# Two-layer residual trunk: differential attention with convolution, forgetting attention, squared-ReLU MLPs

A Trainium2 kernel in Tile, and a series of changes to it. Each change is traced through the code, then its result is given.

The kernel carries 256 tokens of width 2048 through two residual layers: differential attention beside a gated causal convolution, then forgetting attention, each followed by a squared-ReLU MLP. Weights stream by DMA into `raw` tiles and are split by ScalarE and VectorE into an F32R high part `wh` and low part `wl`; TensorE adds three products per term in PSUM. In `gemm_pair` an "S" pair uses seven combined block products and a "C" pair plain products, over four `acc` and four `tp` banks. Generators in `pending` are interleaved with the GEMMs by `step()`, and closures in `late` are issued by `flush()` before new accumulators are taken. Each tag has a fixed number of slots, and generated semaphores order the conflicting readers and writers of a tile, except two TensorE instructions, which keep queue order only, and every reuse of a slot.

## The inputs

The reference program's inputs, by name, type and shape:

~~~text
x: float32 [1, 256, 2048]
norm1_g: float32 [2, 2048]
norm2_g: float32 [2, 2048]
hyb_w_in: float32 [1, 2048, 6144]
hyb_conv_w: float32 [1, 3, 1024]
hyb_dq_g: float32 [1, 64]
hyb_dk_g: float32 [1, 64]
hyb_lq1: float32 [1, 64]
hyb_lk1: float32 [1, 64]
hyb_lq2: float32 [1, 64]
hyb_lk2: float32 [1, 64]
hyb_subln_g: float32 [1, 128]
hyb_w_out: float32 [1, 2048, 2048]
fox_w_in: float32 [1, 2048, 6160]
fox_b_f: float32 [1, 16]
fox_q_g: float32 [1, 128]
fox_k_g: float32 [1, 128]
fox_w_out: float32 [1, 2048, 2048]
mlp_w1: float32 [2, 2048, 8192]
mlp_w2: float32 [2, 8192, 2048]
~~~

## The kernel

This version passes the check below.

~~~python
import math
from contextlib import ExitStack
import concourse.bass as bass
import concourse.tile as tile
from concourse import mybir
from concourse._compat import with_exitstack
F32 = mybir.dt.float32
F32R = mybir.dt.float32r
AF = mybir.ActivationFunctionType
ALU = mybir.AluOpType
AX = mybir.AxisListType
PSUM = bass.MemoryType.PSUM
DRAM = bass.MemoryType.DRAM
P = 128
D = 2048
KT = D // P
CW = 512
NCH = D // CW
EPS = 1e-6
NEG = -1e30
@with_exitstack
def trunk_kernel(
    ctx: ExitStack,
    tc: tile.TileContext,
    x, norm1_g, norm2_g, hyb_w_in, hyb_conv_w, hyb_dq_g, hyb_dk_g,
    hyb_lq1, hyb_lk1, hyb_lq2, hyb_lk2, hyb_subln_g, hyb_w_out,
    fox_w_in, fox_b_f, fox_q_g, fox_k_g, fox_w_out, mlp_w1, mlp_w2, eye,
    out,
):
    nc = tc.nc
    const = ctx.enter_context(tc.tile_pool(name="const", bufs=1))
    resid = ctx.enter_context(tc.tile_pool(name="resid", bufs=1))
    actp = ctx.enter_context(tc.tile_pool(name="actp", bufs=9))
    wraw = ctx.enter_context(tc.tile_pool(name="wraw", bufs=3))
    wspl = ctx.enter_context(tc.tile_pool(name="wspl", bufs=3))
    qkv = ctx.enter_context(tc.tile_pool(name="qkv", bufs=2))
    work = ctx.enter_context(tc.tile_pool(name="work", bufs=2))
    small = ctx.enter_context(tc.tile_pool(name="small", bufs=2))
    dram = ctx.enter_context(tc.tile_pool(name="dram", bufs=1, space=DRAM))
    accp = ctx.enter_context(tc.tile_pool(name="accp", bufs=4, space=PSUM))
    tpp = ctx.enter_context(tc.tile_pool(name="tpp", bufs=4, space=PSUM))
    xall = resid.tile([P, NCH, 2, CW], F32, name="xr")
    xr = [xall[:, n] for n in range(NCH)]
    xv = x[0].rearrange("(t p) d -> p t d", p=P)
    ident = const.tile([P, P], F32, name="ident")
    nc.scalar.dma_start(ident, eye)
    grow = work.tile([P, 2 * P], F32, name="y")[:32, :P]
    nc.sync.dma_start(grow, norm1_g.rearrange("l (k p) -> (l k) p", p=P))
    for t in range(2):
        nc.sync.dma_start(xr[0][:, t, :], xv[:, t, 0:CW])
    nc.scalar.preload_act_table_set("natural_log_exp_and_others")
    g1 = const.tile([P, 32], F32, name="g1")
    ps = tpp.tile([P, CW], F32, name="tp")
    nc.tensor.transpose(ps[:, :32], grow, ident[:32, :32])
    nc.scalar.copy(g1, ps[:, :32])
    NROW = 61
    sv = const.tile([P, NROW], F32, name="sv")
    def gcol(which, l, kt):
        c = l * KT + kt
        return g1[:, c:c + 1] if which == 0 else sv[:, c:c + 1]
    pending = []
    late = []
    def flush():
        while late:
            late.pop(0)()
    def step():
        while pending:
            try:
                next(pending[0])
                return True
            except StopIteration:
                pending.pop(0)
        return False
    def until(done):
        while not done():
            assert step()
    def rsqrt(out_t, ss, inv_n, n):
        v = small.tile([P, n], F32, name=f"rv{n}")
        nc.vector.tensor_scalar(v, ss, inv_n, EPS, ALU.mult, ALU.add)
        y = small.tile([P, n], F32, name=f"ry{n}")
        nc.scalar.activation(y, v, AF.Ln)
        nc.scalar.activation(y, y, AF.Exp, scale=-0.5)
        t = small.tile([P, n], F32, name=f"rt{n}")
        nc.vector.tensor_tensor(t, y, y, ALU.mult)
        nc.vector.scalar_tensor_tensor(t, t, -0.5, v, ALU.mult, ALU.mult)
        nc.vector.scalar_tensor_tensor(out_t, t, 1.5, y, ALU.add, ALU.mult)
    class ActT:
        def __init__(self, row):
            self.row = row
            self.left = 4
            self.both = actp.tile([P, 4, 2, 2 * P], F32R, name="act")
            self.hi = self.both[:, :, 0, :]
            self.lo = self.both[:, :, 1, :]
        def split(self, sel, src, scalar, n):
            hi, lo = self.hi[sel], self.lo[sel]
            if scalar is None:
                nc.scalar.copy(hi, src)
                nc.vector.tensor_tensor(lo, src, hi.bitcast(F32), ALU.subtract)
            else:
                nc.scalar.activation(hi, src, AF.Copy, scale=scalar)
                nc.vector.scalar_tensor_tensor(lo, src, scalar, hi.bitcast(F32), ALU.mult, ALU.subtract)
            self.left -= n
    def split_w(src, shape=(4, CW), parts=1):
        n = src.shape[1]
        wh = wspl.tile([P, *shape], F32R, name="wh")[:, :n]
        wl = wspl.tile([P, *shape], F32R, name="wl")[:, :n]
        for i in range(parts):
            s = slice(i * n // parts, (i + 1) * n // parts)
            nc.scalar.copy(wh[:, s], src[:, s])
            nc.vector.tensor_tensor(wl[:, s], src[:, s], wh[:, s].bitcast(F32), ALU.subtract)
        return wh, wl
    def gemm(acts, w, c0, first=False):
        acc = []
        total = 4 * len(acts)
        i = 0
        for ai, a in enumerate(acts):
            raw = wraw.tile([P, 4, CW], F32, name="raw")
            src = w[a.row:a.row + CW, c0:c0 + CW].rearrange("(k p) n -> p k n", p=P)
            if first and ai == 0:
                for h in range(2):
                    nc.sync.dma_start(raw[:, 2 * h:2 * h + 2, :], src[:, 2 * h:2 * h + 2, :])
            else:
                nc.sync.dma_start(raw, src)
            wh, wl = split_w(raw, parts=2 if first else 1)
            if i == 0:
                flush()
                acc += [accp.tile([P, CW], F32, name="acc") for _ in range(2)]
            until(lambda: a.left <= 0)
            for h in range(2):
                for t in range(2):
                    ts = slice(t * P, (t + 1) * P)
                    for k in (2 * h, 2 * h + 1):
                        st, sp = i + k == 0, i + k == total - 1
                        nc.tensor.matmul(acc[t], a.hi[:, k, ts], wh[:, k, :], start=st, stop=False)
                        nc.tensor.matmul(acc[t], a.hi[:, k, ts], wl[:, k, :], start=False, stop=False)
                        nc.tensor.matmul(acc[t], a.lo[:, k, ts], wh[:, k, :], start=False, stop=sp)
                step()
            i += 4
        return acc
    class Norm:
        def __init__(self, which, l):
            self.which, self.l = which, l
            self.ss = small.tile([P, 2, NCH], F32, name="nss", bufs=3)
            self.acts = [ActT(n * CW) for n in range(NCH)]
            self.rstd = None
        def chunk(self, n):
            a = self.acts[n]
            for j in range(4):
                ps = tpp.tile([P, CW], F32, name="tp")
                for t in range(2):
                    nc.tensor.transpose(ps[:, t * P:(t + 1) * P], xr[n][:, t, j * P:(j + 1) * P], ident)
                a.split((slice(None), j), ps[:, :2 * P], gcol(self.which, self.l, 4 * n + j), 1)
                if j == 1:
                    yield
            for t in range(2):
                junk = work.tile([P, CW], F32, name="junk")
                nc.scalar.activation(junk, xr[n][:, t, :], AF.Square, accum_out=self.ss[:, t, n:n + 1])
            if n == NCH - 1:
                s = small.tile([P, 2], F32, name="nsum")
                nc.vector.tensor_reduce(s, self.ss, AX.X, ALU.add)
                self.rstd = small.tile([P, 2], F32, name="rstd", bufs=3)
                rsqrt(self.rstd, s, 1.0 / D, 2)
            yield
        def finish(self):
            until(lambda: self.rstd is not None)
        def r(self, t):
            self.finish()
            return self.rstd[:, t:t + 1]
    qk_tile = []
    def proj(nm, w, c0, name, first=False):
        acc = gemm(nm.acts, w, c0, first)
        if name == "q":
            qk_tile.append(qkv.tile([P, 4, CW], F32, name="qk"))
        o = qkv.tile([P, 2, CW], F32, name="v") if name == "v" else \
            qk_tile[-1][:, (0 if name == "q" else 2):(2 if name == "q" else 4), :]
        for t in range(2):
            nc.scalar.activation(o[:, t, :], acc[t], AF.Copy, scale=nm.r(t))
        return o
    lam_init = 0.8 - 0.6 * math.exp(-0.3 * 0)
    gains = const.tile([P, 3], F32, name="gains")
    mask = const.tile([P, 3 * P], F32, name="mask")
    ones = const.tile([P, P], F32, name="ones")
    triu = const.tile([P, P], F32, name="triu")
    nlam = const.tile([P, 1], F32, name="nlam")
    bfb = const.tile([P, 16], F32, name="bfb")
    GP = 16 * 32 + 96
    gw = const.tile([P, KT, 16], F32, name="gw")
    gws = const.tile([P, GP], F32R, name="gws")
    def setup():
        rows = work.tile([P, 2 * P], F32, name="y")[:, :P]
        lv = work.tile([P, 12 * P], F32, name="ob", bufs=1)[:, :2 * P].rearrange("p (v d) -> p v d", v=4)
        nc.scalar.dma_start(rows[0:32], norm2_g.rearrange("l (k p) -> (l k) p", p=P))
        nc.scalar.dma_start(rows[32:56], hyb_conv_w[0].rearrange("w (k p) -> (w k) p", p=P))
        for c in range(0, P, 64):
            nc.scalar.dma_start(rows[56:57, c:c + 64], hyb_dq_g)
            nc.scalar.dma_start(rows[57:58, c:c + 64], hyb_dk_g)
        nc.scalar.dma_start(rows[58:59], hyb_subln_g)
        nc.scalar.dma_start(rows[59:60], fox_q_g)
        nc.scalar.dma_start(rows[60:61], fox_k_g)
        for i, v in enumerate((hyb_lq1, hyb_lk1, hyb_lq2, hyb_lk2)):
            nc.scalar.dma_start(lv[:, i, :], v.broadcast_to([P, 64]))
        nc.scalar.dma_start(bfb, fox_b_f.broadcast_to([P, 16]))
        nc.scalar.dma_start(gw, fox_w_in[0, :, 3 * D:3 * D + 16].rearrange("(k p) n -> p k n", p=P))
        nc.gpsimd.memset(mask, 0.0)
        for b in (0, 2):
            nc.gpsimd.affine_select(
                out=mask[:, b * P:(b + 1) * P], in_=mask[:, b * P:(b + 1) * P], pattern=[[-1, P]],
                compare_op=ALU.is_ge, fill=NEG, base=0, channel_multiplier=1)
        nc.gpsimd.memset(ones, 1.0)
        nc.gpsimd.affine_select(
            out=triu, in_=ones, pattern=[[1, P]], compare_op=ALU.is_ge, fill=0.0, base=0,
            channel_multiplier=-1)
        yield
        yield
        ps = tpp.tile([P, CW], F32, name="tp")
        nc.tensor.transpose(ps[:, :NROW], rows[:NROW, :], ident[:NROW, :NROW])
        nc.vector.tensor_copy(sv, ps[:, :NROW])
        nc.vector.scalar_tensor_tensor(gains[:, 0:1], sv[:, 56:57], 64.0 ** -0.5, sv[:, 57:58], ALU.mult, ALU.mult)
        nc.vector.scalar_tensor_tensor(gains[:, 1:2], sv[:, 59:60], 128.0 ** -0.5, sv[:, 60:61], ALU.mult, ALU.mult)
        nc.vector.tensor_scalar(gains[:, 2:3], sv[:, 58:59], 1.0 - lam_init, None, ALU.mult)
        yield
        lp = work.tile([P, 2, P], F32, name="y")[:, :, :64]
        nc.vector.tensor_tensor(lp, lv[:, 0::2, :], lv[:, 1::2, :], ALU.mult)
        ls = small.tile([P, 2], F32, name="ls", bufs=1)
        nc.vector.tensor_reduce(ls, lp, AX.X, ALU.add)
        nc.scalar.activation(ls, ls, AF.Exp)
        nc.vector.tensor_tensor(nlam, ls[:, 1:2], ls[:, 0:1], ALU.subtract)
        nc.vector.tensor_scalar(nlam, nlam, -lam_init, None, ALU.add)
        yield
    def head_norm(tiles, hd):
        g = CW // hd
        m = len(tiles) * 2 * g
        ss = small.tile([P, m], F32, name=f"hss{m}")
        for i, q in enumerate(tiles):
            for t in range(2):
                sq = work.tile([P, CW], F32, name="junk")
                nc.scalar.activation(sq, q[:, t, :], AF.Square)
                nc.vector.tensor_reduce(
                    ss[:, (2 * i + t) * g:(2 * i + t + 1) * g],
                    sq.rearrange("p (h d) -> p h d", d=hd), AX.X, ALU.add)
            yield
        rs = small.tile([P, m], F32, name=f"hrs{m}")
        rsqrt(rs, ss, 1.0 / hd, m)
        for i, q in enumerate(tiles):
            for t in range(2):
                v = q[:, t, :].rearrange("p (h d) -> p h d", d=hd)
                s = rs[:, (2 * i + t) * g:(2 * i + t + 1) * g]
                nc.vector.tensor_tensor(v, v, s.unsqueeze(2).broadcast_to([P, g, hd]), ALU.mult)
        yield
    def qk_transposed(q, k, h, gain):
        ps = tpp.tile([P, CW], F32, name="tp")
        hs = slice(h * P, (h + 1) * P)
        for i, s in enumerate((q, k)):
            for t in range(2):
                o = (2 * i + t) * P
                nc.tensor.transpose(ps[:, o:o + P], s[:, t, hs], ident)
        qk = work.tile([P, 2, 2 * P], F32, name="qkT")
        nc.scalar.activation(qk[:, 0, :], ps[:, :2 * P], AF.Copy, scale=gain)
        nc.vector.tensor_copy(qk[:, 1, :], ps[:, 2 * P:])
        return qk
    SEG = (slice(0, P), slice(P, 3 * P))
    def prob_transposed(p):
        ps = tpp.tile([P, CW], F32, name="tp")
        for b in range(3):
            nc.tensor.transpose(ps[:, b * P:(b + 1) * P], p[:, b * P:(b + 1) * P], ident)
        pT = work.tile([P, 3 * P], F32, name="pT")
        nc.scalar.copy(pT, ps[:, :3 * P])
        return pT
    STAGES = [("T", 0), ("S", 0), ("T", 1), ("S", 1), ("P", 0), ("T", 2), ("A", 0), ("S", 2),
              ("P", 1), ("T", 3), ("A", 1), ("S", 3), ("P", 2), ("A", 2), ("P", 3), ("A", 3)]
    def diff_attention(q, k, v, a):
        yield from head_norm((q, k), 64)
        o = work.tile([P, 12 * P], F32, name="ob", bufs=1)[:, :2 * CW].rearrange("p (t d) -> p t d", t=2)
        qk, pr, pT = {}, {}, {}
        for stage, h in STAGES:
            hs = slice(h * P, (h + 1) * P)
            if stage == "T":
                qk[h] = qk_transposed(q, k, h, gains[:, 0:1])
            elif stage == "S":
                s = work.tile([P, 2, 3 * P], F32, name="s")
                for m in range(2):
                    ms = slice(64 * m, 64 * m + 64)
                    ps = tpp.tile([P, CW], F32, name="tp")
                    nc.tensor.matmul(ps[:, 0:P], qk[h][ms, 0, 0:P], qk[h][ms, 1, 0:P], start=True, stop=True)
                    nc.tensor.matmul(
                        ps[:, P:3 * P], qk[h][ms, 0, P:2 * P], qk[h][ms, 1, :], start=True, stop=True)
                    nc.vector.tensor_tensor(s[:, m, :], ps[:, :3 * P], mask, ALU.add)
                mx = small.tile([P, 2, 2], F32, name="mx")
                rs = small.tile([P, 2, 2], F32, name="rs")
                for t in range(2):
                    nc.vector.tensor_reduce(mx[:, t, :], s[:, :, SEG[t]], AX.X, ALU.max, negate=True)
                for t in range(2):
                    for m in range(2):
                        nc.scalar.activation(
                            s[:, m, SEG[t]], s[:, m, SEG[t]], AF.Exp, bias=mx[:, t, m:m + 1],
                            accum_out=rs[:, t, m:m + 1])
                ri = small.tile([P, 2, 2], F32, name="ri")
                nc.vector.reciprocal(ri, rs)
                nc.vector.tensor_scalar(ri[:, :, 1], ri[:, :, 1], nlam, None, ALU.mult)
                for t in range(2):
                    nc.vector.tensor_scalar(s[:, 1, SEG[t]], s[:, 1, SEG[t]], ri[:, t, 1:2], None, ALU.mult)
                    nc.vector.scalar_tensor_tensor(
                        s[:, 0, SEG[t]], s[:, 0, SEG[t]], ri[:, t, 0:1], s[:, 1, SEG[t]], ALU.mult, ALU.add)
                pr[h] = s[:, 0, :]
            elif stage == "P":
                pT[h] = prob_transposed(pr[h])
            else:
                po = tpp.tile([P, CW], F32, name="tp")
                nc.tensor.matmul(po[:, 0:P], pT[h][:, 0:P], v[:, 0, hs], start=True, stop=True)
                nc.tensor.matmul(po[:, P:2 * P], pT[h][:, P:2 * P], v[:, 0, hs], start=True, stop=False)
                nc.tensor.matmul(po[:, P:2 * P], pT[h][:, 2 * P:3 * P], v[:, 1, hs], start=False, stop=True)
                nc.scalar.copy(o[:, :, hs], po[:, :2 * P].rearrange("p (t d) -> p t d", t=2))
            yield
        yield from head_norm((o,), P)
        for h in range(0, 4, 2):
            ps = tpp.tile([P, CW], F32, name="tp")
            for j in range(2):
                for t in range(2):
                    c = (2 * j + t) * P
                    nc.tensor.transpose(ps[:, c:c + P], o[:, t, (h + j) * P:(h + j + 1) * P], ident)
            a.split((slice(None), slice(h, h + 2)), ps.rearrange("p (k t) -> p k t", k=2), gains[:, 2:3], 2)
            yield
    def conv_mixer(c, u, b, half, a):
        for t in range(2):
            nc.vector.tensor_tensor(c[:, t, :], c[:, t, :], u[:, t, :], ALU.mult)
        yield
        for j in range(4):
            js = slice(j * P, (j + 1) * P)
            ps = tpp.tile([P, CW], F32, name="tp")
            for i, s in enumerate((c, b)):
                for t in range(2):
                    o = (2 * i + t) * P
                    nc.tensor.transpose(ps[:, o:o + P], s[:, t, js], ident)
            z = work.tile([P, 2 * P + 2], F32, name="z")
            nc.vector.memset(z[:, 0:2], 0.0)
            nc.scalar.copy(z[:, 2:], ps[:, :2 * P])
            def wcol(w):
                i = 32 + w * 8 + half * 4 + j
                return sv[:, i:i + 1]
            y = work.tile([P, 2 * P], F32, name="y")
            nc.vector.tensor_scalar(y, z[:, 0:2 * P], wcol(0), None, ALU.mult)
            nc.vector.scalar_tensor_tensor(y, z[:, 1:2 * P + 1], wcol(1), y, ALU.mult, ALU.add)
            nc.vector.scalar_tensor_tensor(y, z[:, 2:2 * P + 2], wcol(2), y, ALU.mult, ALU.add)
            nc.vector.tensor_tensor(y, ps[:, 2 * P:], y, ALU.mult)
            a.split((slice(None), j), y, None, 1)
            yield
    fc = const.tile([P, 2, 16], F32, name="fc")
    fcd = dram.tile([16, 2 * P], F32, name="fcd")
    def forget_gates(nm):
        wv = gws[:, :KT * 32].rearrange("p (k n) -> p k n", n=32)
        nc.scalar.copy(gws[:, KT * 32:], ones[:, :96])
        nc.scalar.copy(wv[:, :, 0:16], gw)
        nc.vector.tensor_tensor(wv[:, :, 16:32], gw, wv[:, :, 0:16].bitcast(F32), ALU.subtract)
        yield
        acc = tpp.tile([P, CW], F32, name="tp")
        for kt in range(KT):
            a = nm.acts[kt // 4]
            lw = gws[:, kt * 32:kt * 32 + P]
            nc.tensor.matmul(acc[:, :2 * P], lw, a.hi[:, kt % 4, :], start=kt == 0, stop=False)
            nc.tensor.matmul(acc[:, :2 * P], lw, a.lo[:, kt % 4, :], start=False, stop=kt == KT - 1)
            if kt % 8 == 7:
                yield
        ft = work.tile([P, 2 * P], F32, name="y")[:32, :]
        nc.vector.tensor_copy(ft, acc[:32, :2 * P])
        yield
        ps = tpp.tile([P, CW], F32, name="tp")
        for t in range(2):
            nc.tensor.transpose(ps[:, t * 32:(t + 1) * 32], ft[:, t * P:(t + 1) * P], ident[:32, :32])
        f = small.tile([P, 2, 32], F32, name="ff", bufs=1)
        nc.vector.tensor_copy(f, ps[:, :64].rearrange("p (t h) -> p t h", t=2))
        nm.finish()
        z = small.tile([P, 2, 16], F32, name="fz", bufs=1)
        nc.vector.tensor_tensor(z, f[:, :, 0:16], f[:, :, 16:32], ALU.add)
        for t in range(2):
            nc.vector.scalar_tensor_tensor(z[:, t, :], z[:, t, :], nm.r(t), bfb, ALU.mult, ALU.add)
        e = small.tile([P, 2, 16], F32, name="fe", bufs=1)
        u = small.tile([P, 2, 16], F32, name="fu", bufs=1)
        d = small.tile([P, 2, 16], F32, name="fd", bufs=1)
        nc.vector.tensor_scalar(e, z, -1.0, None, ALU.mult)
        nc.vector.tensor_tensor(e, e, z, ALU.min)
        nc.scalar.activation(e, e, AF.Exp)
        nc.vector.tensor_scalar(u, e, 1.0, None, ALU.add)
        nc.vector.scalar_tensor_tensor(d, u, -1.0, e, ALU.add, ALU.subtract)
        r = small.tile([P, 2, 16], F32, name="fr", bufs=1)
        nc.vector.reciprocal(r, u)
        nc.vector.tensor_tensor(d, d, r, ALU.mult)
        nc.scalar.activation(u, u, AF.Ln)
        nc.vector.tensor_tensor(u, u, d, ALU.subtract)
        lf = small.tile([P, 2, 16], F32, name="flf", bufs=1)
        nc.vector.scalar_tensor_tensor(lf, z, 0.0, u, ALU.min, ALU.subtract)
        yield
        yield
        yield
        ps = tpp.tile([P, CW], F32, name="tp")
        nc.tensor.matmul(ps[:, 0:16], triu, lf[:, 0, :], start=True, stop=True)
        nc.tensor.matmul(ps[:, 16:32], ones, lf[:, 0, :], start=True, stop=False)
        nc.tensor.matmul(ps[:, 16:32], triu, lf[:, 1, :], start=False, stop=True)
        nc.vector.tensor_copy(fc, ps[:, :32].rearrange("p (t h) -> p t h", t=2))
        yield
        ps = tpp.tile([P, CW], F32, name="tp")
        for t in range(2):
            nc.tensor.transpose(ps[:16, t * P:(t + 1) * P], fc[:, t, :], ident)
        ct = work.tile([P, 2 * P], F32, name="y")[:16, :]
        nc.vector.tensor_scalar(ct, ps[:16, :2 * P], -1.0, None, ALU.mult)
        nc.scalar.dma_start(fcd, ct)
        yield
    def fox_attention(q, k, v, g, a):
        bias = work.tile([P, 12 * P], F32, name="ob", bufs=1).rearrange("p (h b t) -> p h b t", h=4, b=3)
        src = fcd[4 * g:4 * g + 4, :].unsqueeze(0)
        nc.scalar.dma_start(bias[:, :, 0, :], src[:, :, 0:P].broadcast_to([P, 4, P]))
        nc.scalar.dma_start(
            bias[:, :, 1:3, :].rearrange("p h b t -> p h (b t)"), src.broadcast_to([P, 4, 2 * P]))
        tri = mask[:, 0:P].unsqueeze(1).broadcast_to([P, 4, P])
        for b in (0, 2):
            nc.gpsimd.tensor_tensor(bias[:, :, b, :], bias[:, :, b, :], tri, ALU.add)
        bv = bias.rearrange("p h b t -> p h (b t)")
        yield from head_norm((q, k), P)
        qk, pr, pT = {}, {}, {}
        for stage, h in STAGES:
            hs = slice(h * P, (h + 1) * P)
            if stage == "T":
                qk[h] = qk_transposed(q, k, h, gains[:, 1:2])
            elif stage == "S":
                ps = tpp.tile([P, CW], F32, name="tp")
                nc.tensor.matmul(ps[:, 0:P], qk[h][:, 0, 0:P], qk[h][:, 1, 0:P], start=True, stop=True)
                nc.tensor.matmul(ps[:, P:3 * P], qk[h][:, 0, P:2 * P], qk[h][:, 1, :], start=True, stop=True)
                s = work.tile([P, 2, 3 * P], F32, name="s")[:, 0, :]
                mx = small.tile([P, 2], F32, name="fmx")
                rs = small.tile([P, 2], F32, name="frs")
                for t in range(2):
                    nc.vector.scalar_tensor_tensor(
                        s[:, SEG[t]], bv[:, h, SEG[t]], fc[:, t, 4 * g + h:4 * g + h + 1], ps[:, SEG[t]],
                        ALU.add, ALU.add)
                    nc.vector.tensor_reduce(mx[:, t:t + 1], s[:, SEG[t]], AX.X, ALU.max, negate=True)
                    nc.scalar.activation(
                        s[:, SEG[t]], s[:, SEG[t]], AF.Exp, bias=mx[:, t:t + 1], accum_out=rs[:, t:t + 1])
                ri = small.tile([P, 2], F32, name="fri")
                nc.vector.reciprocal(ri, rs)
                for t in range(2):
                    nc.vector.tensor_scalar(s[:, SEG[t]], s[:, SEG[t]], ri[:, t:t + 1], None, ALU.mult)
                pr[h] = s
            elif stage == "P":
                pT[h] = prob_transposed(pr[h])
            else:
                po = tpp.tile([P, CW], F32, name="tp")
                nc.tensor.matmul(po[:, 0:2 * P], v[:, 0, hs], pT[h][:, 0:2 * P], start=True, stop=False)
                nc.tensor.matmul(po[:, P:2 * P], v[:, 1, hs], pT[h][:, 2 * P:3 * P], start=False, stop=True)
                a.split((slice(None), h), po[:, :2 * P], None, 1)
            yield
    def out_proj(acts, w, nxt):
        for part in (acts[:-1], acts[-1:]):
            for n in range(NCH):
                acc = gemm(part, w, n * CW)
                for t in range(2):
                    nc.vector.tensor_tensor(xr[n][:, t, :], acc[t], xr[n][:, t, :], ALU.add)
                if len(part) == 1:
                    pending.append(nxt.chunk(n))
    def gemm_t(acts, w, c0):
        acc = []
        for c in range(2):
            raw = wraw.tile([P, 8, 2 * P], F32, name="raw")
            r0 = c * 8 * P
            nc.sync.dma_start(raw, w[r0:r0 + 8 * P, c0:c0 + 2 * P].rearrange("(k p) n -> p k n", p=P))
            wh, wl = split_w(raw, (8, 2 * P))
            if c == 0:
                flush()
                acc += [accp.tile([P, CW], F32, name="acc") for _ in range(2)]
            for h in range(2):
                a = acts[2 * c + h]
                until(lambda: a.left <= 0)
                for f in range(2):
                    fs = slice(f * P, (f + 1) * P)
                    for k in range(4):
                        st = c + h + k == 0
                        nc.tensor.matmul(
                            acc[f], wh[:, 4 * h + k, fs], a.both[:, k, :, :].rearrange("p s t -> p (s t)"), start=st, stop=False)
                    for k in range(4):
                        sp = (c, h, k) == (1, 1, 3)
                        nc.tensor.matmul(acc[f][:, 2 * P:], wl[:, 4 * h + k, fs], a.hi[:, k, :], start=False, stop=sp)
                step()
        return acc
    KINDS = "SCSCSCCC"
    class PairS:
        def __init__(self):
            self.t = actp.tile([P, 8, 2, P], F32R, name="act")
        def fill(self, f):
            nc.vector.tensor_tensor(f[:, 4:6], f[:, 0:2], f[:, 1:4:2], ALU.subtract)
            nc.vector.tensor_tensor(f[:, 6], f[:, 5], f[:, 0], ALU.subtract)
            nc.vector.tensor_tensor(f[:, 7], f[:, 2], f[:, 6], ALU.add)
            nc.scalar.copy(self.t[:, :, 0, :], f)
            nc.vector.tensor_tensor(self.t[:, :, 1, :], f, self.t[:, :, 0, :].bitcast(F32), ALU.subtract)
        def part(self, i):
            return self.t[:, i, 0, :], self.t[:, i, 1, :]
    class PairC:
        def __init__(self, t):
            self.t = t
        def fill(self, f):
            f = f[:, :4].rearrange("p (k t) n -> p k (t n)", k=2)
            nc.scalar.copy(self.t[:, :, 0, :], f)
            nc.vector.tensor_tensor(self.t[:, :, 1, :], f, self.t[:, :, 0, :].bitcast(F32), ALU.subtract)
        def part(self, k, t):
            ts = slice(t * P, (t + 1) * P)
            return self.t[:, k, 0, ts], self.t[:, k, 1, ts]
    def hidden(nm, w, c0):
        pairs, half = [], None
        for i, kind in enumerate(KINDS):
            acc = gemm_t(nm.acts, w, c0 + 2 * i * P)
            if kind == "S":
                p = PairS()
            elif half is not None:
                p, half = PairC(half), None
            elif "C" in KINDS[i + 1:]:
                t = actp.tile([P, 4, 2, 2 * P], F32R, name="act")
                p, half = PairC(t[:, :2]), t[:, 2:]
            else:
                p = PairC(qkv.tile([P, 2, 2, 2 * P], F32R, name="v"))
            pairs.append(p)
            def take(acc=acc, p=p):
                f = qkv.tile([P, 4, CW], F32, name="qk")[:, :2].rearrange("p a (f n) -> p (a f) n", n=P)
                for j in range(2):
                    fj = f[:, 2 * j:2 * j + 2].rearrange("p t n -> p (t n)")
                    nc.scalar.copy(fj, acc[j][:, 2 * P:])
                    nc.vector.tensor_tensor(fj, acc[j][:, :2 * P], fj, ALU.add)
                f4 = f[:, :4].rearrange("p t n -> p (t n)")
                nc.vector.scalar_tensor_tensor(f4, f4, 0.0, f4, ALU.max, ALU.mult)
                p.fill(f)
            late.append(take)
        return pairs
    def products(acc, a, b, started, last):
        nc.tensor.matmul(acc, a[0], b[0], start=not started, stop=False)
        nc.tensor.matmul(acc, a[0], b[1], start=False, stop=False)
        nc.tensor.matmul(acc, a[1], b[0], start=False, stop=last)
    def gemm_pair(pairs, w, r0, n, r2, done):
        B = {}
        live = set()
        for i, (kind, p) in enumerate(zip(KINDS, pairs)):
            raw = wraw.tile([P, 4, CW], F32, name="raw")
            nc.sync.dma_start(
                raw.rearrange("p (k h) n -> p k (h n)", k=2),
                w[r0 + 2 * i * P:r0 + 2 * (i + 1) * P, n * CW:(n + 2) * CW].rearrange("(k p) n -> p k n", p=P))
            more = KINDS[i + 1:]
            if kind == "S":
                T = qkv.tile([P, 4, CW], F32, name="qk")
                nc.vector.tensor_tensor(
                    T[:, 0:2], raw[:, 1:3], raw[:, 0:1].broadcast_to([P, 2, CW]), ALU.add)
                nc.vector.tensor_tensor(T[:, 2], T[:, 1], raw[:, 1], ALU.add)
                nc.vector.tensor_tensor(T[:, 3], T[:, 2], raw[:, 3], ALU.add)
                wa, wb = split_w(raw[:, 1:4]), split_w(T)
            else:
                wa = split_w(raw)
            if i == 0:
                flush()
                for nm in ("P2", "Q3", "Q4", "X"):
                    B[nm] = accp.tile([P, CW], F32, name="acc")
                for nm in ("P1", "Q5", "P7", "P6"):
                    B[nm] = tpp.tile([P, CW], F32, name="tp")
            def mul(bank, a, ws, j, last):
                products(B[bank], a, (ws[0][:, j, :], ws[1][:, j, :]), bank in live, last)
                live.add(bank)
            if kind == "S":
                for bank, f, ws, j in (
                        ("P1", 0, wa, 0), ("P2", 2, wa, 2), ("Q3", 7, wa, 1),
                        ("Q5", 5, wb, 0), ("P7", 4, wb, 1), ("P6", 6, wb, 2), ("Q4", 3, wb, 3)):
                    mul(bank, p.part(f), ws, j, "S" not in more and bank in ("P1", "Q5", "P7", "P6"))
            else:
                for k in range(2):
                    for bank, t, h in (("P2", 0, 1), ("Q3", 0, 0), ("X", 1, 0), ("Q4", 1, 1)):
                        mul(bank, p.part(k, t), wa, 2 * k + h, not more and k == 1)
            if i == KINDS.rindex("S") + 1:
                E = qkv.tile([P, 4, CW], F32, name="qk")
                nc.scalar.copy(E[:, 3], B["P1"])
                nc.vector.tensor_tensor(E[:, 2], B["P6"], E[:, 3], ALU.add)
                nc.vector.tensor_tensor(E[:, 1], B["P7"], E[:, 2], ALU.add)
                nc.vector.tensor_tensor(
                    E[:, 0:3:2], B["Q5"].unsqueeze(1).broadcast_to([P, 2, CW]), E[:, 1:3], ALU.subtract)
                for t in (1, 0):
                    x2 = xall[:, n:n + 2, t, :]
                    e = E[:, 2 - 2 * t:4 - 2 * t]
                    nc.vector.scalar_tensor_tensor(x2, e, r2[:, t:t + 1], x2, ALU.mult, ALU.add)
                done(0)
            step()
        def final():
            for bank, m, t in (("P2", n + 1, 0), ("Q3", n, 0), ("X", n, 1), ("Q4", n + 1, 1)):
                nc.vector.scalar_tensor_tensor(
                    xr[m][:, t, :], B[bank], r2[:, t:t + 1], xr[m][:, t, :], ALU.mult, ALU.add)
                done(1, m, t)
        late.append(final)
    def mlp(nm, l, nxt):
        ov = out[0].rearrange("(t p) d -> p t d", p=P)
        r2 = None
        for g in range(4):
            pairs = hidden(nm, mlp_w1[l], g * D)
            if g == 0:
                r2 = small.tile([P, 2], F32, name="r2", bufs=3)
                for t in range(2):
                    nc.vector.tensor_tensor(r2[:, t:t + 1], nm.r(t), nm.r(t), ALU.mult)
            for n in (0, 2):
                def done(stage, m=None, t=None, n=n, g=g):
                    if g != 3:
                        return
                    if nxt is None:
                        if stage == 1:
                            q = nc.sync if t == 0 else nc.scalar
                            q.dma_start(ov[:, t, m * CW:(m + 1) * CW], xr[m][:, t, :])
                    elif n == 2 and stage == 0:
                        pending.extend([nxt.chunk(0), nxt.chunk(1)])
                    elif n == 2 and (m, t) == (n + 1, 1):
                        pending.extend([nxt.chunk(2), nxt.chunk(3)])
                gemm_pair(pairs, mlp_w2[l], g * D, n, r2, done)
        if nxt is None:
            flush()
    def load_x(n):
        if n > 0:
            nc.sync.dma_start(xr[n], xv[:, :, n * CW:(n + 1) * CW])
        yield from nm.chunk(n)
    nm = Norm(0, 0)
    pending += [load_x(n) for n in range(NCH)] + [setup()]
    w = hyb_w_in[0]
    C = 1024
    acts = []
    for g in range(2):
        q = proj(nm, w, 3 * C + g * CW, "q", first=g == 0)
        k = proj(nm, w, 4 * C + g * CW, "k")
        v = proj(nm, w, 5 * C + g * CW, "v")
        acts.append(ActT(C + g * CW))
        pending.append(diff_attention(q, k, v, acts[-1]))
    for g in range(2):
        c = proj(nm, w, C + g * CW, "q")
        u = proj(nm, w, 2 * C + g * CW, "k")
        b = proj(nm, w, g * CW, "v")
        acts.append(ActT(g * CW))
        pending.append(conv_mixer(c, u, b, g, acts[-1]))
    nm2 = Norm(1, 0)
    out_proj(acts, hyb_w_out[0], nm2)
    nm = Norm(0, 1)
    mlp(nm2, 0, nm)
    w = fox_w_in[0]
    acts = []
    for g in range(4):
        q = proj(nm, w, g * CW, "q")
        if g == 0:
            pending.append(forget_gates(nm))
        k = proj(nm, w, D + g * CW, "k")
        v = proj(nm, w, 2 * D + g * CW, "v")
        acts.append(ActT(g * CW))
        pending.append(fox_attention(q, k, v, g, acts[-1]))
    nm2 = Norm(1, 1)
    out_proj(acts, fox_w_out[0], nm2)
    mlp(nm2, 1, None)
_INS = ["x", "norm1_g", "norm2_g", "hyb_w_in", "hyb_conv_w", "hyb_dq_g", "hyb_dk_g",
        "hyb_lq1", "hyb_lk1", "hyb_lq2", "hyb_lk2", "hyb_subln_g", "hyb_w_out",
        "fox_w_in", "fox_b_f", "fox_q_g", "fox_k_g", "fox_w_out", "mlp_w1", "mlp_w2"]
_OUTS = [((1, 256, 2048), "float32")]
def kernel(**inputs):
    import numpy as _np
    import concourse.bacc as _bacc
    import concourse.tile as _tile
    from concourse import mybir as _mybir
    from concourse.bass_utils import run_bass_kernel_spmd as _run
    nc = _bacc.Bacc("TRN2", target_bir_lowering=False, num_devices=1, dynamic_dma_scratch_size=1024)
    arrays, args = {}, []
    for name in _INS:
        a = _np.ascontiguousarray(inputs[name])
        arrays[f"in_{name}_dram"] = a
        args.append(nc.dram_tensor(f"in_{name}_dram", a.shape, _mybir.dt.from_np(a.dtype), kind="ExternalInput").ap())
    arrays["eye_dram"] = _np.eye(P, dtype=_np.float32)
    args.append(nc.dram_tensor("eye_dram", (P, P), _mybir.dt.float32, kind="ExternalInput").ap())
    for i, (shape, dtype) in enumerate(_OUTS):
        dt = _mybir.dt.from_np(_np.dtype(dtype))
        args.append(nc.dram_tensor(f"out_{i}_dram", shape, dt, kind="ExternalOutput").ap())
    with _tile.TileContext(nc) as tc:
        trunk_kernel(tc, *args)
    r = _run(nc, [arrays], core_ids=[0])
    got = tuple(r.results[0][f"out_{i}_dram"] for i in range(len(_OUTS)))
    return got[0]
~~~

## The check

Each version is built for the chip and then run in the instruction-level simulator with its race detector on. The run must end, and the outputs must be finite and agree with the reference within bounds. A version can fail by a data race (a PSUM bank conflict among them), a semaphore race, a deadlock, NaN or inf, wrong values, a read of memory that it has not written, or a refusal by the build. The simulator fills memory that was never written with NaN and refuses most reads of bytes that still belong to an earlier tile. Tile gives a tile its slot at its first write; tiles of one tag take their slots in the order in which the code first writes them, while other ready work may be reordered; a deadlock over slots is found when the kernel is built.

## Change 1, to the kernel above

~~~diff
--- before.py
+++ after.py
@@ -184,8 +184,6 @@
     nlam = const.tile([P, 1], F32, name="nlam")
     bfb = const.tile([P, 16], F32, name="bfb")
     GP = 16 * 32 + 96
-    gw = const.tile([P, KT, 16], F32, name="gw")
-    gws = const.tile([P, GP], F32R, name="gws")
     def setup():
         rows = work.tile([P, 2 * P], F32, name="y")[:, :P]
         lv = work.tile([P, 12 * P], F32, name="ob", bufs=1)[:, :2 * P].rearrange("p (v d) -> p v d", v=4)
@@ -200,7 +198,6 @@
         for i, v in enumerate((hyb_lq1, hyb_lk1, hyb_lq2, hyb_lk2)):
             nc.scalar.dma_start(lv[:, i, :], v.broadcast_to([P, 64]))
         nc.scalar.dma_start(bfb, fox_b_f.broadcast_to([P, 16]))
-        nc.scalar.dma_start(gw, fox_w_in[0, :, 3 * D:3 * D + 16].rearrange("(k p) n -> p k n", p=P))
         nc.gpsimd.memset(mask, 0.0)
         for b in (0, 2):
             nc.gpsimd.affine_select(
@@ -347,6 +344,11 @@
     fc = const.tile([P, 2, 16], F32, name="fc")
     fcd = dram.tile([16, 2 * P], F32, name="fcd")
     def forget_gates(nm):
+        gt = actp.tile([P, 16 * P], F32R, name="act")
+        gws = gt[:, :GP]
+        gw = work.tile([P, 2 * P], F32, name="y").rearrange("p (k n) -> p k n", n=16)
+        nc.scalar.dma_start(gw, fox_w_in[0, :, 3 * D:3 * D + 16].rearrange("(k p) n -> p k n", p=P))
+        yield
         wv = gws[:, :KT * 32].rearrange("p (k n) -> p k n", n=32)
         nc.scalar.copy(gws[:, KT * 32:], ones[:, :96])
         nc.scalar.copy(wv[:, :, 0:16], gw)
@@ -479,7 +481,7 @@
                         nc.tensor.matmul(acc[f][:, 2 * P:], wl[:, 4 * h + k, fs], a.hi[:, k, :], start=False, stop=sp)
                 step()
         return acc
-    KINDS = "SCSCSCCC"
+    KINDS = "SCSDSCSC"
     class PairS:
         def __init__(self):
             self.t = actp.tile([P, 8, 2, P], F32R, name="act")
@@ -509,7 +511,7 @@
                 p = PairS()
             elif half is not None:
                 p, half = PairC(half), None
-            elif "C" in KINDS[i + 1:]:
+            elif i < 3:
                 t = actp.tile([P, 4, 2, 2 * P], F32R, name="act")
                 p, half = PairC(t[:, :2]), t[:, 2:]
             else:
@@ -533,11 +535,23 @@
     def gemm_pair(pairs, w, r0, n, r2, done):
         B = {}
         live = set()
+        def load(i):
+            raw = wraw.tile([P, 4, CW], F32, name="raw")
+            src = w[r0 + 2 * i * P:r0 + 2 * (i + 1) * P, n * CW:(n + 2) * CW].rearrange("(k p) n -> p k n", p=P)
+            nc.sync.dma_start(raw.rearrange("p (k h) n -> p k (h n)", k=2), src)
+            if KINDS[i] != "D":
+                return raw, None
+            wl = wspl.tile([P, 4, CW], F32R, name="wl")
+            nc.scalar.activation(wl, raw, AF.Copy, scale=-1.0)
+            for k in range(2):
+                nc.gpsimd.dma_start(
+                    wl.rearrange("p (k h) n -> p k (h n)", k=2)[:, k], src[:, k], accum_op=ALU.add)
+            return raw, wl
+        ahead = {}
         for i, (kind, p) in enumerate(zip(KINDS, pairs)):
-            raw = wraw.tile([P, 4, CW], F32, name="raw")
-            nc.sync.dma_start(
-                raw.rearrange("p (k h) n -> p k (h n)", k=2),
-                w[r0 + 2 * i * P:r0 + 2 * (i + 1) * P, n * CW:(n + 2) * CW].rearrange("(k p) n -> p k n", p=P))
+            raw, wl = ahead.pop(i, None) or load(i)
+            if KINDS[i + 1:i + 2] == "D":
+                ahead[i + 1] = load(i + 1)
             more = KINDS[i + 1:]
             if kind == "S":
                 T = qkv.tile([P, 4, CW], F32, name="qk")
@@ -546,6 +560,9 @@
                 nc.vector.tensor_tensor(T[:, 2], T[:, 1], raw[:, 1], ALU.add)
                 nc.vector.tensor_tensor(T[:, 3], T[:, 2], raw[:, 3], ALU.add)
                 wa, wb = split_w(raw[:, 1:4]), split_w(T)
+            elif kind == "D":
+                wa = wspl.tile([P, 4, CW], F32R, name="wh"), wl
+                nc.scalar.copy(wa[0], raw)
             else:
                 wa = split_w(raw)
             if i == 0:
@@ -562,6 +579,13 @@
                         ("P1", 0, wa, 0), ("P2", 2, wa, 2), ("Q3", 7, wa, 1),
                         ("Q5", 5, wb, 0), ("P7", 4, wb, 1), ("P6", 6, wb, 2), ("Q4", 3, wb, 3)):
                     mul(bank, p.part(f), ws, j, "S" not in more and bank in ("P1", "Q5", "P7", "P6"))
+            elif kind == "D":
+                for q in (0, 2, 1):
+                    for k in range(2):
+                        for bank, t, h in (("P2", 0, 1), ("Q3", 0, 0), ("X", 1, 0), ("Q4", 1, 1)):
+                            nc.tensor.matmul(
+                                B[bank], p.part(k, t)[q // 2], wa[q % 2][:, 2 * k + h, :], start=bank not in live, stop=False)
+                            live.add(bank)
             else:
                 for k in range(2):
                     for bank, t, h in (("P2", 0, 1), ("Q3", 0, 0), ("X", 1, 0), ("Q4", 1, 1)):
@@ -657,7 +681,7 @@
     import concourse.tile as _tile
     from concourse import mybir as _mybir
     from concourse.bass_utils import run_bass_kernel_spmd as _run
-    nc = _bacc.Bacc("TRN2", target_bir_lowering=False, num_devices=1, dynamic_dma_scratch_size=1024)
+    nc = _bacc.Bacc("TRN2", target_bir_lowering=False, num_devices=1, dynamic_dma_scratch_size=4096)
     arrays, args = {}, []
     for name in _INS:
         a = _np.ascontiguousarray(inputs[name])
~~~

The change moves the gate weights into `act` and `y` tiles, enlarges the DMA scratch, and adds a "D" kind whose low weight part `wl` comes from a negated copy plus accumulating DMAs. Two things are to be checked: whether `wl` holds `raw` minus `wh` before its matmuls read it, and whether the `act`, `v`, `raw` and `wl` slots suffice in first-write order.

`load(3)` first writes `wl` by `nc.scalar.activation(wl, raw, AF.Copy, scale=-1.0)`, the negative of what `nc.scalar.copy(wa[0], raw)` rounds into `wh`. Two `accum_op=ALU.add` DMAs then add the same DRAM rows, each into its own half `[:, k]`. The Trainium skill, "DMA: Bandwidth & Descriptors", allows accumulate and cast from GpSimd only and requires earlier accesses to have finished. The activation, the DMAs and the `q == 1` matmuls all touch one tile, so completion semaphores chain them, and `wl` is `raw` minus `wh`.

"SCSDSCSC" makes four `PairS` tiles and one `act` tile shared by i = 1 and 3: five beside the four of `nm.acts`, nine slots. `gt` beside four `nm.acts` and four `ActT` is also nine. Trips i = 5 and 7 fill the two `v` slots. At i = 2, `raw` 1, 2 and 3 use three slots, and the preloaded `wl` precedes the two of `split_w`; their slots come from trips 0 and 1, already issued. `const` gives up 3456 bytes against 3072 more scratch.

Verdict: it passes the check.

Result: the version passed the check.

## Change 2, to the kernel above

~~~diff
--- before.py
+++ after.py
@@ -100,6 +100,15 @@
                 nc.scalar.activation(hi, src, AF.Copy, scale=scalar)
                 nc.vector.scalar_tensor_tensor(lo, src, scalar, hi.bitcast(F32), ALU.mult, ALU.subtract)
             self.left -= n
+    ORDERS = [
+        lambda kk: [(t, k, p) for t in range(2) for k in kk for p in (0, 1, 2)],
+        lambda kk: [(t, k, p) for t in range(2) for k in kk for p in (0, 2, 1)],
+        lambda kk: [(t, k, p) for t in range(2) for p in (0, 1, 2) for k in kk],
+        lambda kk: [(t, k, p) for k in kk for t in range(2) for p in (0, 1, 2)],
+        lambda kk: [(t, k, p) for k in kk for p in (0, 2, 1) for t in range(2)],
+        lambda kk: [(t, k, p) for k in kk for p in (0, 1, 2) for t in range(2)],
+    ]
+    turn = [0, 0]
     def split_w(src, shape=(4, CW), parts=1):
         n = src.shape[1]
         wh = wspl.tile([P, *shape], F32R, name="wh")[:, :n]
@@ -127,15 +136,17 @@
                 acc += [accp.tile([P, CW], F32, name="acc") for _ in range(2)]
             until(lambda: a.left <= 0)
             for h in range(2):
-                for t in range(2):
+                kk = (2 * h, 2 * h + 1)
+                seq = ORDERS[turn[0] % len(ORDERS)](kk)
+                for j, (t, k, p) in enumerate(seq):
                     ts = slice(t * P, (t + 1) * P)
-                    for k in (2 * h, 2 * h + 1):
-                        st, sp = i + k == 0, i + k == total - 1
-                        nc.tensor.matmul(acc[t], a.hi[:, k, ts], wh[:, k, :], start=st, stop=False)
-                        nc.tensor.matmul(acc[t], a.hi[:, k, ts], wl[:, k, :], start=False, stop=False)
-                        nc.tensor.matmul(acc[t], a.lo[:, k, ts], wh[:, k, :], start=False, stop=sp)
+                    x = (a.lo if p == 2 else a.hi)[:, k, ts]
+                    st = i + 2 * h == 0 and all(q[0] != t for q in seq[:j])
+                    sp = i + 2 * h + 2 == total and all(q[0] != t for q in seq[j + 1:])
+                    nc.tensor.matmul(acc[t], x, (wl if p == 1 else wh)[:, k, :], start=st, stop=sp)
                 step()
             i += 4
+        turn[0] += 1
         return acc
     class Norm:
         def __init__(self, which, l):
@@ -468,15 +479,15 @@
             for h in range(2):
                 a = acts[2 * c + h]
                 until(lambda: a.left <= 0)
-                for f in range(2):
+                for f, k, p in TORDERS[turn[1] % len(TORDERS)]:
                     fs = slice(f * P, (f + 1) * P)
-                    for k in range(4):
-                        st = c + h + k == 0
+                    if p == 0:
                         nc.tensor.matmul(
-                            acc[f], wh[:, 4 * h + k, fs], a.both[:, k, :, :].rearrange("p s t -> p (s t)"), start=st, stop=False)
-                    for k in range(4):
-                        sp = (c, h, k) == (1, 1, 3)
-                        nc.tensor.matmul(acc[f][:, 2 * P:], wl[:, 4 * h + k, fs], a.hi[:, k, :], start=False, stop=sp)
+                            acc[f], wh[:, 4 * h + k, fs], a.both[:, k, :, :].rearrange("p s t -> p (s t)"),
+                            start=c + h + k == 0, stop=False)
+                    else:
+                        nc.tensor.matmul(acc[f][:, 2 * P:], wl[:, 4 * h + k, fs], a.hi[:, k, :], start=False,
+                                         stop=(c, h, k) == (1, 1, 3))
                 step()
         return acc
     KINDS = "SCSCSCCC"
@@ -525,6 +536,7 @@
                 nc.vector.scalar_tensor_tensor(f4, f4, 0.0, f4, ALU.max, ALU.mult)
                 p.fill(f)
             late.append(take)
+            turn[1] += 1
         return pairs
     def products(acc, a, b, started, last):
         nc.tensor.matmul(acc, a[0], b[0], start=not started, stop=False)
@@ -585,6 +597,12 @@
                     xr[m][:, t, :], B[bank], r2[:, t:t + 1], xr[m][:, t, :], ALU.mult, ALU.add)
                 done(1, m, t)
         late.append(final)
+    TORDERS = [
+        [(f, k, p) for f in range(2) for p in range(2) for k in range(4)],
+        [(f, k, p) for p in range(2) for k in range(4) for f in range(2)],
+        [(f, k, p) for p in range(2) for f in range(2) for k in range(4)],
+        [(f, k, p) for f in range(2) for k2 in (0, 2) for p in range(2) for k in (k2, k2 + 1)],
+    ]
     def mlp(nm, l, nxt):
         ov = out[0].rearrange("(t p) d -> p t d", p=P)
         r2 = None
~~~

The change makes `gemm` and `gemm_t` issue their matmuls in orders picked from the tables `ORDERS` and `TORDERS`, which rotate per `gemm` call and per `gemm_t` call. Two things are to be checked: whether in every order the `start=True` matmul is the first into its `acc` bank and covers the columns accumulated later, and whether every order issues each required product exactly once.

Each `ORDERS` list holds triples `(t, k, p)`. `st` needs `i + 2 * h == 0` and no earlier triple of the same `t`, so it is true once per `acc[t]`, on that bank's first matmul, which writes all 512 columns. In all four `TORDERS` lists `(f, 0, 0)` precedes every other triple of the same `f`. With `c + h + k == 0` it streams `a.both[:, k, :, :]`, 2 × 256 = 512 columns, so columns 256 to 511, where `wl` adds, are started. The Trainium skill, "PSUM — Partial Sum Buffer", confines a start's clearing to its own bank, and each `acc` tile is one bank. The first place holds.

Every `ORDERS` list has 2 × 2 × 3 = 12 distinct triples, with `p` selecting hi·wh, hi·wl or lo·wh. Every `TORDERS` list has 2 × 4 × 2 = 16; the `k2` form still visits k = 0 to 3 once per `p`. `turn[0]` advances after the `acts` loop and `turn[1]` after `gemm_t` returns, so one call keeps one order. No product is lost or repeated.

Verdict: it passes the check.

Result: the version passed the check.

## Change 3, on top of change 1

~~~diff
--- before.py
+++ after.py
@@ -481,7 +481,7 @@
                         nc.tensor.matmul(acc[f][:, 2 * P:], wl[:, 4 * h + k, fs], a.hi[:, k, :], start=False, stop=sp)
                 step()
         return acc
-    KINDS = "SCSDSCSC"
+    KINDS = "SCSCSCCC"
     class PairS:
         def __init__(self):
             self.t = actp.tile([P, 8, 2, P], F32R, name="act")
~~~

The change sets `KINDS` back to "SCSCSCCC" and leaves the "D" code paths and the `i < 3` test in `hidden` in place. Two things are to be checked: whether the two `v` slots suffice for all `PairC` tiles that `hidden` keeps live at once, and whether `gemm_pair` reads P1, Q5, P7 and P6 into `E` only after their last products.

With "SCSCSCCC" and `i < 3`, `hidden` makes one shared `act` tile at i = 1, and i = 3 takes its `half`. At i = 5, 6 and 7 `half` is None and `i < 3` is false, so each takes a `v` tile: three tiles for two slots.

The third is first written by `p.fill(f)` when `gemm_pair` for n = 0 flushes. Both slots are held by pairs 5 and 6, which are read for n = 0 and again for n = 2. The n = 2 products need four new `acc` tiles, but n = 0 holds all four as P2, Q3, Q4 and X until `final` reads them. `final` waits for the i = 7 products of n = 0, and those read the unwritten pair 7. Pair 7 waits on pairs 5 and 6, they on n = 2, n = 2 on `final`, and `final` on pair 7: the circle is closed.

The second place is in order: P1, Q5, P7 and P6 get their last products at i = 4, and `E` is filled at i = 5.

Verdict: it deadlocks.

Result: the version deadlocked.

~~~text
DeadlockException: Deadlock detected!
Tile v_3686 (needed by I-3710, InstTensorCopy from kernel.py::501) is waiting for a slot of tag 'v' (without tag= or offset=, a tile's tag is its name) of pool 'qkv' (bufs=2); all of that tag's slots are held by v_3512, v_3599.
Tile acc_3986 (needed by I-3997, InstMatmult from kernel.py::532) is waiting for a slot of tag 'acc' (without tag= or offset=, a tile's tag is its name) of pool 'accp' (bufs=4); all of that tag's slots are held by acc_3712, acc_3713, acc_3714, acc_3715.
Tile wh_4017 (needed by I-4019, InstTensorCopy from kernel.py::109) is waiting for a slot of tag 'wh' (without tag= or offset=, a tile's tag is its name) of pool 'wspl' (bufs=3); all of that tag's slots are held by wh_3940, wh_3974, wh_3978.
[cut]
~~~

## Change 4, to the kernel above

~~~diff
--- before.py
+++ after.py
@@ -509,7 +509,7 @@
                 p = PairS()
             elif half is not None:
                 p, half = PairC(half), None
-            elif "C" in KINDS[i + 1:]:
+            elif i < 3:
                 t = actp.tile([P, 4, 2, 2 * P], F32R, name="act")
                 p, half = PairC(t[:, :2]), t[:, 2:]
             else:
~~~

The change replaces the test in `hidden` that decides when a `PairC` gets a shared `act` tile by `i < 3`, with `KINDS` unchanged. Two things are to be checked: whether each `act` tile's two halves go to distinct `PairC` objects, and whether the `v` tag with `bufs=2` can hold every `PairC` tile that stays live until the last `gemm_pair` of its group.

`KINDS` is "SCSCSCCC". At i = 1 the test `i < 3` is true, so a `PairC` receives `t[:, :2]`, and i = 3 receives `t[:, 2:]` through `half`. The halves are disjoint and go to two objects, so the first place holds.

At i = 5, 6 and 7 `half` is None and `i < 3` is false, so three `PairC` objects each get a `qkv` tile named "v", with `bufs=2`. Pairs 5 and 6 are filled first and occupy both slots. They are released only after `gemm_pair` for n = 2 has read them. Pair 7's `p.fill(f)`, flushed at the start of `gemm_pair` for n = 0, waits for a slot.

The i = 7 products of n = 0 into P2, Q3, X and Q4 read pair 7, so those banks stay open and `final` cannot read them. They hold all four `acc` slots, so n = 2 cannot start its P2, Q3, Q4 or X. Without n = 2, pairs 5 and 6 never release a `v` slot: each step waits on the next, and nothing moves.

Verdict: it deadlocks.

Result: the version deadlocked.

~~~text
DeadlockException: Deadlock detected!
Tile v_3689 (needed by I-3713, InstTensorCopy from kernel.py::499) is waiting for a slot of tag 'v' (without tag= or offset=, a tile's tag is its name) of pool 'qkv' (bufs=2); all of that tag's slots are held by v_3515, v_3602.
Tile acc_3989 (needed by I-4000, InstMatmult from kernel.py::530) is waiting for a slot of tag 'acc' (without tag= or offset=, a tile's tag is its name) of pool 'accp' (bufs=4); all of that tag's slots are held by acc_3715, acc_3716, acc_3717, acc_3718.
Tile wh_4020 (needed by I-4022, InstTensorCopy from kernel.py::109) is waiting for a slot of tag 'wh' (without tag= or offset=, a tile's tag is its name) of pool 'wspl' (bufs=3); all of that tag's slots are held by wh_3943, wh_3977, wh_3981.
[cut]
~~~

## Change 5, to the kernel above

~~~diff
--- before.py
+++ after.py
@@ -657,7 +657,7 @@
     import concourse.tile as _tile
     from concourse import mybir as _mybir
     from concourse.bass_utils import run_bass_kernel_spmd as _run
-    nc = _bacc.Bacc("TRN2", target_bir_lowering=False, num_devices=1, dynamic_dma_scratch_size=1024)
+    nc = _bacc.Bacc("TRN2", target_bir_lowering=False, num_devices=1, dynamic_dma_scratch_size=4096)
     arrays, args = {}, []
     for name in _INS:
         a = _np.ascontiguousarray(inputs[name])
~~~

The change raises `dynamic_dma_scratch_size` from 1024 to 4096 and alters nothing else. Two things are to be checked: whether the per-partition SBUF left beside the larger scratch holds all the pools, `actp`, `wspl` and `work` included, and whether the queues that issue this kernel's DMAs work unchanged with the new scratch size.

The pools' per-partition sizes follow from names, shapes and `bufs`: `const` 7 KiB, `resid` 16, `actp` 9 × 8 = 72, `wraw` 3 × 8 = 24, `wspl` 2 × 3 × 8 = 48, `qkv` 16 + 8 = 24. `work` holds `y` 2, `junk` 4, `ob` 6, `qkT` 4, `s` 6, `pT` 3 and `z` just over 2, so above 27. Together they pass 218 KiB.

The Trainium skill, "SBUF — State Buffer", gives 224 KiB per partition, from which the descriptor scratch is taken. At 4096 bytes 220 KiB remain, so `small`, the last SBUF pool opened, finds under 2 KiB. Its `rsqrt` tiles, padded to 32 bytes, take 256 × 3 × 2 = 1536 bytes, `hss` and `hrs` 896, and the gate tiles `ff` to `flf` 1024: more than 3 KiB before the rest. The pool cannot be placed.

The queues themselves would not notice. Every `dma_start` goes through `nc.sync` or `nc.scalar`, whose descriptors use no SBUF ring; `nc.gpsimd` issues no DMA here. The space alone stops the build.

Verdict: the build refuses it.

Result: the version was refused by the build.

~~~text
ValueError: Not enough space for pool "small" with 4.125 kb per partition, max_allocated=0 in MemoryType.SB. There was 1.78125 kb per partition left
  Pool allocated at kernel.py:38
  line 672, in kernel: trunk_kernel(tc, *args)
~~~

## Change 6, on top of change 2

~~~diff
--- before.py
+++ after.py
@@ -479,15 +479,15 @@
             for h in range(2):
                 a = acts[2 * c + h]
                 until(lambda: a.left <= 0)
-                for f, k, p in TORDERS[turn[1] % len(TORDERS)]:
+                for f in range(2):
                     fs = slice(f * P, (f + 1) * P)
-                    if p == 0:
+                    for k in range(4):
+                        st = c + h + k == 0
                         nc.tensor.matmul(
-                            acc[f], wh[:, 4 * h + k, fs], a.both[:, k, :, :].rearrange("p s t -> p (s t)"),
-                            start=c + h + k == 0, stop=False)
-                    else:
-                        nc.tensor.matmul(acc[f][:, 2 * P:], wl[:, 4 * h + k, fs], a.hi[:, k, :], start=False,
-                                         stop=(c, h, k) == (1, 1, 3))
+                            acc[f], wh[:, 4 * h + k, fs], a.both[:, k, :, :].rearrange("p s t -> p (s t)"), start=st, stop=False)
+                    for k in range(4):
+                        sp = (c, h, k) == (1, 1, 3)
+                        nc.tensor.matmul(acc[f][:, 2 * P:], wl[:, 4 * h + k, fs], a.hi[:, k, :], start=False, stop=sp)
                 step()
         return acc
     KINDS = "SCSCSCCC"
@@ -536,7 +536,6 @@
                 nc.vector.scalar_tensor_tensor(f4, f4, 0.0, f4, ALU.max, ALU.mult)
                 p.fill(f)
             late.append(take)
-            turn[1] += 1
         return pairs
     def products(acc, a, b, started, last):
         nc.tensor.matmul(acc, a[0], b[0], start=not started, stop=False)
@@ -597,12 +596,6 @@
                     xr[m][:, t, :], B[bank], r2[:, t:t + 1], xr[m][:, t, :], ALU.mult, ALU.add)
                 done(1, m, t)
         late.append(final)
-    TORDERS = [
-        [(f, k, p) for f in range(2) for p in range(2) for k in range(4)],
-        [(f, k, p) for p in range(2) for k in range(4) for f in range(2)],
-        [(f, k, p) for p in range(2) for f in range(2) for k in range(4)],
-        [(f, k, p) for f in range(2) for k2 in (0, 2) for p in range(2) for k in (k2, k2 + 1)],
-    ]
     def mlp(nm, l, nxt):
         ov = out[0].rearrange("(t p) d -> p t d", p=P)
         r2 = None
~~~

The change restores the fixed matmul order in `gemm_t` and removes `TORDERS` and the `turn[1]` update, while `gemm` keeps its rotating `ORDERS`. Two things are to be checked: whether the first matmul into each `acc[f]` starts the bank over all columns that the `wl` products later add to, and whether `ORDERS` gives each `acc[t]` in `gemm` exactly one start, ahead of its other products.

In `gemm_t`, `st = c + h + k == 0` is true only at c = h = k = 0, once for each `f`. That matmul is the first into `acc[f]` and streams `a.both[:, k, :, :]` as 2 × 256 = 512 columns, the whole bank. The `wl` loop follows in the same `f` pass and adds to `acc[f][:, 2 * P:]`, columns 256 to 511, all of them started. Later `(c, h)` trips use `start=False`. Two `c`, two `h` and four `k` give 16 products of each sort, one per k-tile, and no remaining line names `TORDERS` or moves `turn[1]`.

In `gemm`, each of the six `ORDERS` lists holds 2 × 2 × 3 = 12 distinct triples per `h`. `st` needs `i + 2 * h == 0` and no earlier triple with the same `t`, so each `acc[t]` gets one start, ahead of its other products, over all 512 columns. `p` picks hi·wh, hi·wl and lo·wh once for each `t` and `k`. `turn[0]` advances after the `acts` loop, so the order is constant within a call.

Verdict: it passes the check.

Result: the version passed the check.

## Change 7, on top of change 2

~~~diff
--- before.py
+++ after.py
@@ -136,17 +136,15 @@
                 acc += [accp.tile([P, CW], F32, name="acc") for _ in range(2)]
             until(lambda: a.left <= 0)
             for h in range(2):
-                kk = (2 * h, 2 * h + 1)
-                seq = ORDERS[turn[0] % len(ORDERS)](kk)
-                for j, (t, k, p) in enumerate(seq):
+                for t in range(2):
                     ts = slice(t * P, (t + 1) * P)
-                    x = (a.lo if p == 2 else a.hi)[:, k, ts]
-                    st = i + 2 * h == 0 and all(q[0] != t for q in seq[:j])
-                    sp = i + 2 * h + 2 == total and all(q[0] != t for q in seq[j + 1:])
-                    nc.tensor.matmul(acc[t], x, (wl if p == 1 else wh)[:, k, :], start=st, stop=sp)
+                    for k in (2 * h, 2 * h + 1):
+                        st, sp = i + k == 0, i + k == total - 1
+                        nc.tensor.matmul(acc[t], a.hi[:, k, ts], wh[:, k, :], start=st, stop=False)
+                        nc.tensor.matmul(acc[t], a.hi[:, k, ts], wl[:, k, :], start=False, stop=False)
+                        nc.tensor.matmul(acc[t], a.lo[:, k, ts], wh[:, k, :], start=False, stop=sp)
                 step()
             i += 4
-        turn[0] += 1
         return acc
     class Norm:
         def __init__(self, which, l):
~~~

The change restores the fixed matmul order in `gemm` and drops the `turn[0]` update, while `gemm_t` keeps its rotating `TORDERS`. Two things are to be checked: whether every `TORDERS` entry issues the starting matmul of `acc[f]` before any `wl` product into that bank, and whether the restored loops in `gemm` start each `acc[t]` once and accumulate all three products for every `k`.

`TORDERS` has four lists of `(f, k, p)`. The first runs, for each `f`, all four `p` = 0 entries before the `p` = 1 ones; the second and third run all eight `p` = 0 entries before any `p` = 1; the fourth runs, for each `f`, k = 0 and 1 with `p` = 0 before its first `p` = 1. So `(f, 0, 0)` always comes first for its bank. At c = h = 0 it has `start` true and writes 512 columns through `a.both[:, k, :, :]`, which covers `acc[f][:, 2 * P:]`. Each list has 16 distinct entries, and `turn[1]` advances only after `gemm_t` returns.

In `gemm`, `k` runs over `(2 * h, 2 * h + 1)`, so `st = i + k == 0` is true once per `t`, on the hi·wh matmul of i = 0, k = 0. The hi·wl and lo·wh matmuls beside it have `start=False`. Four `k` with three products give 12 matmuls per `acc[t]` and activation tile, each pair of parts once. `sp` falls on k = 3 of the last tile. `ORDERS` and `turn[0]` have no reader left.

Verdict: it passes the check.

Result: the version passed the check.

## Change 8, on top of change 1

~~~diff
--- before.py
+++ after.py
@@ -560,9 +560,6 @@
                 nc.vector.tensor_tensor(T[:, 2], T[:, 1], raw[:, 1], ALU.add)
                 nc.vector.tensor_tensor(T[:, 3], T[:, 2], raw[:, 3], ALU.add)
                 wa, wb = split_w(raw[:, 1:4]), split_w(T)
-            elif kind == "D":
-                wa = wspl.tile([P, 4, CW], F32R, name="wh"), wl
-                nc.scalar.copy(wa[0], raw)
             else:
                 wa = split_w(raw)
             if i == 0:
~~~

The change removes the "D" branch that paired a new `wh` with the preloaded `wl`, so kind "D" takes its weights from `split_w(raw)`, while `load` still fills its own `wl`. Two things are to be checked: whether the three `wl` slots admit the additional tile in first-write order, and whether the "D" matmuls index the high and low parts that `split_w` returns correctly.

At i = 2, `load(3)` first writes one `wl`, then `split_w(raw[:, 1:4])` and `split_w(T)` write two more, which fills the three slots. `split_w(raw)` at i = 3 writes a fourth. No matmul reads the preloaded tile any longer: its accessors are the activation and the two accumulating DMAs, which need only `raw` and DRAM rows. Its slot is free once both DMAs have completed, so the fourth tile waits on nothing later than itself, and no accumulating write can land in it. The two `wl` tiles of i = 4 reuse slots freed by the i = 2 products, issued earlier. `raw` 3 stays until the split at i = 3, while `raw` 4 takes the slot of `raw` 1.

`split_w` returns `wh, wl`, each `[:, :4]`, with `wl` equal to `raw` minus `wh`. The loop over `q` in (0, 2, 1) uses `wa[q % 2]` and `p.part(k, t)[q // 2]`: hi·wh, lo·wh, hi·wl. `2 * k + h` stays within 0 to 3, and all four banks are already in `live`, so every product accumulates.

Verdict: it passes the check.

Result: the version passed the check.
